# A change to a kernel

A Trainium2 kernel in raw Bass. Each change is traced through the code before it is run; then its result is given, and at the end why.

## The inputs

From the reference program:

~~~python
D_MODEL = 1024
BATCH = 1
SEQ = 512
DEPTH = 2
CTX_LEN = 256
GRID_W = 64
HEAD_DIM = 64
N_MIXERS = 4
GROUP_WIDTH = D_MODEL // N_MIXERS
GROUP_HEADS = GROUP_WIDTH // HEAD_DIM
Q_BLOCK = 128
MLA_NOPE = HEAD_DIM
MLA_ROPE = HEAD_DIM // 2
MLA_V = HEAD_DIM
MLA_KV_RANK = D_MODEL // 8
SWA_KV_HEADS = GROUP_HEADS // 2
SWA_WINDOW = 128
SWA_BLOCK = 128
NA_KH = 8
NA_KW = 16
NA_QB_W = 16
NA_KB_W = NA_QB_W + NA_KW
RET_CHUNK = 128
PEER_HEADS = 8
PEER_NKEYS = 128
PEER_EXPERTS = PEER_NKEYS * PEER_NKEYS
PEER_TOPK = 16
PEER_DKEY = 256
PEER_TOKEN_BLOCK = 128
ADA_CHUNKS = 6
ROPE_BASE = 10000.0
EPS = 1e-6
NEG_INF = -1e30
IN_SPLITS = (
    GROUP_HEADS * (MLA_NOPE + MLA_ROPE),
    MLA_KV_RANK,
    MLA_ROPE,
    GROUP_HEADS * HEAD_DIM,
    SWA_KV_HEADS * HEAD_DIM,
    SWA_KV_HEADS * HEAD_DIM,
    GROUP_WIDTH,
    GROUP_WIDTH,
    GROUP_WIDTH,
    GROUP_WIDTH,
    GROUP_WIDTH,
    GROUP_WIDTH,
    GROUP_WIDTH,
    GROUP_WIDTH,
)
def setup_inputs(seed: int = 0) -> dict:
    key = jax.random.key(seed)
    ks = jax.random.split(key, 26)
    f32 = jnp.float32
    L, D, H = DEPTH, D_MODEL, GROUP_HEADS
    nrm = lambda k, shape, s: jax.random.normal(k, shape, f32) * s
    gain = lambda k, shape: 1.0 + 0.02 * jax.random.normal(k, shape, f32)
    decay0 = jnp.asarray(np.log(2.0 ** (5 + np.arange(H)) - 1.0), f32)
    return {
        "x": nrm(ks[0], (BATCH, SEQ, D), 1.0),
        "c": nrm(ks[1], (BATCH, D), 1.0),
        "ctx": nrm(ks[2], (BATCH, CTX_LEN, D), 1.0),
        "c_ctx": nrm(ks[3], (D,), 1.0),
        "ada_w": nrm(ks[4], (L, D, ADA_CHUNKS * D), 0.5 * D ** -0.5),
        "ada_b": nrm(ks[5], (L, ADA_CHUNKS * D), 0.01),
        "norm_mix_g": gain(ks[6], (L, D)),
        "w_in": nrm(ks[7], (L, D, IN_WIDTH), D ** -0.5),
        "mla_kv_norm_g": gain(ks[8], (L, MLA_KV_RANK)),
        "mla_w_ukv": nrm(ks[9], (L, MLA_KV_RANK, H * (MLA_NOPE + MLA_V)), MLA_KV_RANK ** -0.5),
        "swa_sink": nrm(ks[10], (L, H), 0.5),
        "na_rpb": nrm(ks[11], (L, H, 2 * NA_KH - 1, 2 * NA_KW - 1), 0.1),
        "ret_decay_f": decay0 + nrm(ks[12], (L, H), 0.1),
        "ret_decay_b": decay0 + nrm(ks[13], (L, H), 0.1),
        "ret_gn_f": gain(ks[14], (L, GROUP_WIDTH)),
        "ret_gn_b": gain(ks[15], (L, GROUP_WIDTH)),
        "mix_beta": gain(ks[16], (L, D)),
        "w_out": nrm(ks[17], (L, D, D), D ** -0.5),
        "norm_ffn_g": gain(ks[18], (L, D)),
        "peer_wq": nrm(ks[19], (L, D, PEER_HEADS * PEER_DKEY), D ** -0.5),
        "peer_k1": nrm(ks[20], (L, PEER_NKEYS, PEER_DKEY // 2), (PEER_DKEY // 2) ** -0.5),
        "peer_k2": nrm(ks[21], (L, PEER_NKEYS, PEER_DKEY // 2), (PEER_DKEY // 2) ** -0.5),
        "peer_u": nrm(ks[22], (L, PEER_EXPERTS, D), D ** -0.5),
        "peer_v": nrm(ks[23], (L, PEER_EXPERTS, D), 0.5),
        "final_norm_g": gain(ks[24], (D,)),
    }
def setup_inputs(seed=0):
    import zlib
    import numpy as np
    out = dict(_drawn_inputs(seed))
    spreads = {}
    factors = {'ada_b': 2.798,
     'norm_mix_g': 4.054,
     'mla_kv_norm_g': 8.0,
     'swa_sink': 8.0,
     'na_rpb': 8.0,
     'ret_gn_f': 7.492,
     'ret_gn_b': 7.307,
     'mix_beta': 5.813,
     'norm_ffn_g': 24.704,
     'final_norm_g': 8.216}
    for name, (base, spread) in spreads.items():
        noise = np.random.default_rng([zlib.crc32(name.encode()), seed]).standard_normal(out[name].shape)
        drawn = base * np.exp(spread * noise) if base else spread * noise
        out[name] = jnp.asarray(drawn.astype(out[name].dtype))
    for name, factor in factors.items():
        out[name] = (out[name] * factor).astype(out[name].dtype)
    return out
~~~

## The kernel

This version passes the check below. Parts that the changes do not touch are left out, as marked.

~~~python
from contextlib import ExitStack
import numpy as np
import concourse.bass as bass
from concourse import mybir
F32 = mybir.dt.float32
U32 = mybir.dt.uint32
ALU = mybir.AluOpType
ACT = mybir.ActivationFunctionType
AX = mybir.AxisListType.X
P = 128
D = 1024
KD = D // P
LAYERS = 2
NCTX, NLAT = 256, 512
TILES = (NCTX + NLAT) // P
CT = NCTX // P
TOK = NCTX + NLAT
HEADS, HD = 4, 64
# ... lines 19 to 29 left out
ADA_CHUNKS = 6 * D // CH
MOD_FIRST = 4
MOD_BEFORE_FFN = ((7, 8), (9,), (), (), (), ())
MOD_EARLY = (2, 5, 7, 10)
MOD_BETWEEN = ((4, 5, 6), (7,), (8,), (9,), (10,), (11,))
PH, NKEYS, TOPK = 8, 128, 16
SLOTS = PH * TOPK
# ... lines 37 to 45 left out
BATCH = 2
# ... lines 47 to 49 left out
def na_mask():
    out = np.zeros((4, P, ROWS, 32), np.float32)
    p = np.arange(P)
    for j, cb in enumerate(col_starts()):
# ... lines 54 to 97 left out
        before = self.n
# ... lines 99 to 103 left out
def attention_items(kind, layer):
    items = []
    for t in range(CT if layer == LAYERS - 1 else 0, TILES):
# ... lines 107 to 118 left out
def first_layer_counts():
    c = {}
    for value, names in (
        (TILES, "c0 c0r c1 c1r c4 c4e c5 c5d c5e ckn ckr cks kd qe qt rke rkt sqe sqt u vme vmm "
                "ge gx gr gv oc inner osq pfb rg rm ro ry rye ryt topk stg xa xf"),
# ... lines 124 to 132 left out
        (16 * 2, "nt rtab gt gt2"),
# ... lines 134 to 149 left out
def att_base(kind, layer):
    per = [HEADS * TILES, HEADS * (TILES - CT)]
    return 3 * per[0] * layer + ("mla", "swa", "na").index(kind) * per[layer]
def nb_(which, layer):
    return 2 * TILES * layer + TILES * which
def width(spans):
    return sum(w for _, w in spans)
def build(nc, a, out):
    ctx = ExitStack()
    with ctx:
# ... lines 160 to 162 left out
        def S(name):
            if name not in sems:
                sems[name] = ctx.enter_context(nc.semaphore(name))
            return sems[name]
        xs = sb("xs", [P, TILES, D])
        hT = sb("hT", [P, KD, TOK])
        yT = sb("yT", [P, KD, TOK])
        wring = sb("wring", [P, WRING, GROUP_K, CH])
        ident = sb("ident", [P, P])
# ... lines 172 to 183 left out
        eps = sb("eps", [P, 1])
        ones = sb("ones", [P, 2])
        stat = sb("stat", [P, 4, 8])
# ... lines 187 to 189 left out
        ps = ctx.enter_context(nc.psum_tensor("ps", [P, 8, 512], F32))
# ... lines 191 to 211 left out
        rq = view(0, [2, TOK]); rk = view(6 * K, [2, TOK]); rkr = view(12 * K, [TILES, GW])
# ... lines 213 to 217 left out
        gates = view(42 * K, [2, D]); hrow = view(62 * K, [2, D]); junk = view(70 * K, [D])
# ... lines 219 to 223 left out
        uvr = view(0, [UVRING, 2 * D])
# ... lines 225 to 232 left out
        mod_late = tuple(hflat[:, i * D:(i + 1) * D].rearrange("p (a b) -> p a b", b=CH) for i in range(2))
        def mod_place(M, c):
            rows, bias = (mrow, adab) if M == 0 else mod_early if c < MOD_EARLY[-1] else mod_late
            return rows[:, c % 2, :], bias[:, c % 2, :]
        h2 = yT[:, :, :].rearrange("p a b -> p (a b)").rearrange("p (t d) -> p t d", d=D)
        norm_tables = ((h2[:, 0:4, :], h2[:, 4, :]), (view(0, [4, D]), view(16 * K, [D])))
        xt = hflat[:, 0:D]; gjunk = hflat[:, D:2 * D]; gtab = hflat[:, 2 * D:4 * D].rearrange("p (a b) -> p a b", b=D)
        dg = hflat[:, 4 * D:5 * D].rearrange("p (a b) -> p a b", b=P)
        small = hflat[:, 5 * D:6 * D]
# ... lines 242 to 249 left out
        def B(name, layer):
            return counts[name] if layer else 0
        scores_d = nc.dram_tensor("scores", (TILES, P, 2 * PH, NKEYS), F32, kind="Internal").ap()
        mods = nc.dram_tensor("mods", (LAYERS, 2, 6 * D), F32, kind="Internal").ap()
        block = ctx.enter_context(nc.Block())
        LAST = LAYERS - 1
        first_out = [0, CT]
        @block.sync
        def _(sp):
# ... lines 259 to 279 left out
            sp.dma_start(ident[:, :], a["c_ident"]).then_inc(S("in"), 16)
            sp.dma_start(xs[:, 0:CT, :], a["ctx"].rearrange("(t p) d -> p t d", p=P)).then_inc(S("in"), 16)
            sp.dma_start(xs[:, CT:TILES, :], a["x"].rearrange("(t p) d -> p t d", p=P)).then_inc(S("in"), 16)
# ... lines 283 to 289 left out
            for L in range(LAYERS):
                made = TILES - first_out[L]
                stream = [(a["w_in"][L], col, name, count, split) for col, name, count, split in (
                    (C_QCKV, "c0", TILES, True), (C_SWA, "c1", TILES, True), (C_NAQK, "c2", 4, False),
                    (C_NAV_RQ, "c3", 4, False), (C_RKV, "c4", TILES, True), (C_GATE, "c5", made, True))]
                after = {}
                if L < LAST:
# ... lines 297 to 300 left out
                for i, chunk in enumerate(stream):
# ... lines 302 to 304 left out
                if L < LAST:
# ... lines 306 to 313 left out
            for t in range(TILES - CT):
                sp.wait_ge(S("fin"), t + 1)
                sp.dma_start(out[t * P:(t + 1) * P, :], xs[:, CT + t, :]).then_inc(S("out"), 16)
            sp.wait_ge(S("out"), 16 * (TILES - CT))
        @block.tensor
        def _(pe):
# ... lines 320 to 328 left out
            def rows_chunk(L, tiles, ready, between=None, ctx_from=0, free=None):
                for half in range(2):
                    g = take(1)
                    for kk in range(GROUP_K):
                        k = half * GROUP_K + kk
                        for i, t in enumerate(tiles):
                            if k == 0 and free:
                                pe.wait_ge(free[0], free[1] + i + 1)
                            c0 = ctx_from if L == LAST and t < CT else 0
                            m = pe.matmul(ps[:, t, c0:CH], hT_or_y[0][:, k, t * P:(t + 1) * P],
                                          wring[:, g % WRING, kk, c0:CH], start=(k == 0), stop=(k == KD - 1))
                            if k == KD - 1 and t != tiles[-1]:
                                m.then_inc(ready, 1)
                    if half == 0:
                        m.then_inc(S("w_half"), 1)
                        if between:
                            between()
                m.then_inc(ready, 1)
            hT_or_y = [hT]
            for L in range(LAYERS):
# ... lines 349 to 362 left out
                if L:
                    pe.wait_ge(S("layer"), L)
# ... lines 365 to 368 left out
                def norm_transposes(tag, tiles, rows, between=None):
                    for i, t in enumerate(tiles):
# ... lines 371 to 375 left out
                        for k in range(KD):
                            m = pe.transpose(ps[:, 2 * (i % 2) + k // 4, (k % 4) * P:(k % 4 + 1) * P],
                                             rows(i, t)[:, k * P:(k + 1) * P], ident[:, :])
# ... lines 379 to 389 left out
                rows_chunk(L, range(TILES), S("c0"), ctx_from=384)
                pe.wait_ge(S("kre"), B("kre", L) + 1)
                for t in range(lo, TILES):
# ... lines 393 to 397 left out
                    for h in range(HEADS):
                        m = pe.transpose(ps[0:MLA_QK, 6 + t % 2, h * P:(h + 1) * P],
                                         prow[:, t % 3, h * MLA_QK:(h + 1) * MLA_QK], ident[:, :])
# ... lines 401 to 403 left out
                for t in range(TILES):
                    m = pe.transpose(ps[0:MLA_QK, 6 + t // 4, (t % 4) * P:(t % 4 + 1) * P], krrow[:, t, :], ident[:, :])
                m.then_inc(S("krt"), 1)
                pe.wait_ge(S("ckn"), B("ckn", L) + TILES)
                for t in range(TILES):
                    m = pe.transpose(ps[:, 4 + t // 4, (t % 4) * P:(t % 4 + 1) * P], ckv[:, t, :], ident[:, :])
# ... lines 410 to 427 left out
                rows_chunk(L, range(TILES), S("c1"), ctx_from=GW)
                for t in range(TILES):
# ... lines 430 to 434 left out
                    for b in range(2 if t >= lo else 0):
                        pe.transpose(ps[:, 6 + t % 2, b * P:(b + 1) * P],
                                     prow[:, t % 3, b * P:(b + 1) * P],
                                     ident[:, :])
                    pe.transpose(ps[:, 6 + t % 2, 2 * P:3 * P], prow[:, t % 3, GW:GW + P],
                                 ident[:, :]).then_inc(S("sqt"), 1)
                pe.wait_ge(S("sqe"), B("sqe", L) + TILES)
                def attention(kind):
# ... lines 443 to 470 left out
                    def turn(i):
# ... lines 472 to 475 left out
                        for b in range(w // P):
                            m = pe.transpose(ps[:, 4 + b // 4, (b % 4) * P:(b % 4 + 1) * P],
                                             pr[:, i % 2, b * P:(b + 1) * P], ident[:, :])
                        m.then_inc(S("a_t"), 1)
                    def values(i):
# ... lines 481 to 499 left out
                        for b, v in enumerate(rows):
# ... lines 501 to 503 left out
                    def turn_y(j):
                        pe.wait_ge(S("a_y"), ab + HEADS * (j + 1))
                        for b in range(2):
                            m = pe.transpose(ps[:, 7, b * P:(b + 1) * P], yr[:, j % 2, b * P:(b + 1) * P], ident[:, :])
# ... lines 508 to 530 left out
                for b in range(4):
                    if b % 2 == 0:
                        g = take(1)
                    for k in range(KD):
                        m = pe.matmul(ps[:, b, :], by_columns(g)[:, k, b % 2 * P:(b % 2 + 1) * P], hT[:, k, NCTX:TOK], start=(k == 0), stop=(k == KD - 1))
                    for k in range(KD if lo == 0 or b < 2 else 0):
                        m = pe.matmul(ps[:, 4 + b, 0:NCTX], by_columns(g)[:, k, b % 2 * P:(b % 2 + 1) * P],
                                      hT[:, k, 0:NCTX], start=(k == 0), stop=(k == KD - 1))
                    m.then_inc(S("c3"), 1)
                pe.wait_ge(S("c3e"), B("c3e", L) + 4)
                for v in range(9):
                    if v >= 2:
                        pe.wait_ge(S("vne"), B("vne", L) + v - 1)
                    first = v * P if v < CT else NCTX + HD * (v - CT)
                    for b in range(2):
                        m = pe.transpose(ps[:, 6 + v % 2, b * P:(b + 1) * P], pr[:, b, first:first + P], ident[:, :])
                    m.then_inc(S("vnt"), 1)
# ... lines 548 to 569 stand in the diff
                                          rv[:, t, b * P:(b + 1) * P], start=True, stop=True)
                    m.then_inc(S("u"), 1)
                if L < LAST:
                    modulation(L + 1, range(MOD_EARLY[0], MOD_EARLY[1]))
                    pe.wait_ge(S("mrow"), B("mrow", L + 1) + MOD_EARLY[1])
                pe.wait_ge(S("st"), B("st", L) + 1)
                pe.wait_ge(S("qd"), B("qd", L) + 4)
                def turn_out(j):
                    pe.wait_ge(S("ry"), B("ry", L) + j + 1)
                    if j >= 2:
                        pe.wait_ge(S("rye"), B("rye", L) + j - 1)
                    for b in range(2):
                        m = pe.transpose(ps[:, 6 + j % 2, b * P:(b + 1) * P], on[:, j % 3, b * P:(b + 1) * P], ident[:, :])
                    m.then_inc(S("ryt"), 1)
                for i in range(n + 1):
                    if i < n:
                        t = tiles[i]
# ... lines 587 to 616 left out
                rows_chunk(L, tiles, S("op"), last_outputs)
                if L < LAST:
                    modulation(L + 1, range(MOD_EARLY[1], MOD_EARLY[2]))
                rows_chunk(L, tiles, S("op"), free=(S("og"), B("og", L)))
                hT_or_y[0] = hT
                pe.wait_ge(S("og"), B("og", L) + 2 * len(tiles))
                norm_transposes(1, tiles, lambda i, t: h2[:, t, :],
                                None if L == LAST else lambda i: modulation(L + 1, MOD_BEFORE_FFN[i]))
# ... lines 625 to 652 left out
                                  qTb[:, j % 2, t * P:(t + 1) * P], keysT[:, j % 2, :], start=True, stop=True)
                m.then_inc(S("fs"), 1)
                if L < LAST:
                    pe.wait_ge(S("fse"), B("fse", L) + 2 * PH)
                    modulation(L + 1, range(MOD_EARLY[3], ADA_CHUNKS))
                pe.wait_ge(S("fse"), B("fse", L) + 2 * PH)
                with pe.Fori(0, len(tiles)) as i:
                    pe.wait_ge(S("stg"), B("stg", L) + i + 1)
                    for s in range(SLOTS):
                        pe.wait_ge(S("dg"), B("dg", L) + SLOTS * i + s + 1)
                        for h in range(2):
                            m = pe.matmul(ps[:, h, :], dg[:, s % 8, :], uvr[:, s % UVRING, D + 512 * h:D + 512 * h + 512],
                                          start=(s == 0), stop=(s == SLOTS - 1))
                        m.then_inc(S("em"), 1)
        @block.scalar
        def _(act):
# ... lines 669 to 674 stand in the diff
                tiles = list(range(lo, TILES))
                if L:
                    act.wait_ge(S("layer"), L)
                def load_bias(M, c):
                    act.dma_start(mod_place(M, c)[1][0:1, :], a["ada_b"][M:M + 1, c * CH:(c + 1) * CH]).then_inc(S(f"ab{c % 2}"), 16)
                def modulation(M, chunks, end):
                    for c in chunks:
                        act.wait_ge(S("mps"), B("mps", M) + c + 1)
                        if c + 2 < end:
                            load_bias(M, c + 2)
                        if c >= 2:
                            act.wait_ge(S(f"ms{c % 2}"), B(f"ms{c % 2}", M) + 16 * (c // 2))
                        nc.scalar.activation(mod_place(M, c)[0][0:2, :], ps[0:2, 6 + c % 2, :], ACT.Copy).then_inc(S("mrow"), 1)
                        act.wait_ge(S("mrow"), B("mrow", M) + c + 1)
                        act.dma_start(mods[M, :, c * CH:(c + 1) * CH], mod_place(M, c)[0][0:2, :]).then_inc(S(f"ms{c % 2}"), 16)
                def squares(tag, tiles):
                    act.wait_ge(S("eps"), 1)
                    for i, t in enumerate(tiles):
                        if tag:
                            act.wait_ge(S("xo"), B("xo", L) + len(tiles) + i + 1)
                        nc.scalar.activation(junk, xs[:, t, :], ACT.Square, accum_out=stat[:, 0, t:t + 1]).then_inc(S("n_sq"), 1)
                        act.wait_ge(S("n_sq"), nb_(tag, L) + i + 1)
                        nc.scalar.activation(stat[:, 1, t:t + 1], stat[:, 0, t:t + 1], ACT.Sqrt, scale=1.0 / D, bias=eps[:, 0:1]).then_inc(S("n_rt"), 1)
                def load_tables(M, tag, chunks):
# ... lines 699 to 701 left out
                    for s in range(2):
                        for w, c in ((0, 3 * tag + 1), (1, 3 * tag)):
                            act.dma_start(tabs[:, 2 * s + w, :], mods[M, s:s + 1, c * D:(c + 1) * D].partition_broadcast(P).rearrange("a b c -> a (b c)")).then_inc(S("n_tab"), 16)
                    g = a["norm_ffn_g"] if tag else a["norm_mix_g"]
                    act.dma_start(gain, g[M:M + 1, :].partition_broadcast(P).rearrange("a b c -> a (b c)")).then_inc(S("n_tab"), 16)
# ... lines 707 to 713 left out
                def norm(tag, tiles, between=None):
                    for i, t in enumerate(tiles):
# ... lines 716 to 749 left out
                nc.scalar.activation(stat[:, 1, 0:TILES], stat[:, 0, 0:TILES], ACT.Sqrt, scale=1.0 / P, bias=eps[:, 0:1]).then_inc(S("ckq"), 1)
# ... lines 751 to 756 left out
                def sq_out(t):
                    act.wait_ge(S("sqt"), B("sqt", L) + t + 1)
                    if t >= lo:
                        nc.scalar.activation(sq[:, :, t * P:(t + 1) * P], ps[:, 6 + t % 2, 0:2 * P].rearrange("p (b q) -> p b q", q=P), ACT.Copy, scale=0.125)
# ... lines 761 to 775 left out
                def attention(kind):
# ... lines 777 to 779 left out
                    def y_out(j):
# ... lines 781 to 783 left out
                        for b in range(2):
# ... lines 785 to 791 left out
                            m = nc.scalar.activation(dst, src, ACT.Copy, scale=beta[:, kb + b:kb + b + 1])
                        m.then_inc(S("a_ye"), 1)
                    for i in range(N + 3):
                        if i < N:
# ... lines 796 to 800 left out
                            if kind == "swa":
                                nc.scalar.activation(att[:, 3, c:c + 1], smallw[:, items[i][1]:items[i][1] + 1], ACT.Exp, bias=att[:, 1, c:c + 1])
                            nc.scalar.activation(pr[:, i % 2, 0:w], ps[:, 2 * (i % 2):2 * (i % 2) + 2, :].rearrange("p a b -> p (a b)")[:, 0:w],
                                                 ACT.Exp, scale=MLA_SCALE if kind == "mla" else 1.0,
                                                 bias=att[:, 1, c:c + 1], accum_out=att[:, 2, c:c + 1]).then_inc(S("a_exp"), 1)
# ... lines 806 to 811 left out
                for b in range(4):
                    act.wait_ge(S("c2"), B("c2", L) + b + 1)
                    dst, s = (nq, 0.125) if b < 2 else (nk, 1.0)
                    m = nc.scalar.activation(by_strip(dst[:, b % 2, NCTX:TOK]), ps[:, b, :].rearrange("p (r s c) -> p r s c", r=ROWS, c=8), ACT.Copy, scale=s)
                    if lo == 0 or b >= 2:
                        m = nc.scalar.activation(dst[:, b % 2, 0:NCTX], ps[:, 4 + b, 0:NCTX], ACT.Copy, scale=s)
# ... lines 818 to 832 left out
                for t in range(TILES):
                    act.wait_ge(S("c4"), B("c4", L) + t + 1)
                    nc.scalar.activation(rkr[:, t, :], ps[:, t, 0:GW], ACT.Copy, scale=0.125)
                    nc.scalar.activation(rv[:, t, :], ps[:, t, GW:2 * GW], ACT.Copy).then_inc(S("c4e"), 1)
                dec = smallw[:, 4:16]
                act.wait_ge(S("dabs"), B("dabs", L) + 1)
                nc.scalar.activation(rsm[:, 12:24], rsm[:, 0:12], ACT.Exp, scale=-1.0).then_inc(S("dex"), 1)
                act.wait_ge(S("dex"), B("dex", L) + 1)
                nc.scalar.activation(rsm[:, 24:36], rsm[:, 12:24], ACT.Ln, bias=1.0).then_inc(S("dln"), 1)
                act.wait_ge(S("lg"), B("lg", L) + 1)
                nc.scalar.activation(rsm[:, 56:64], rsm[:, 48:56], ACT.Exp).then_inc(S("kd8"), 1)
                nc.scalar.activation(rsm[:, 0:4], rsm[:, 44:48], ACT.Exp, scale=float(P)).then_inc(S("cd"), 1)
                act.wait_ge(S("rtab"), B("rtab", L) + 32)
                for d in range(2):
                    for h in range(HEADS):
                        c = 36 + 4 * d + h
                        nc.scalar.activation(dt_[:, d, h, :], rtab[:, d, :], ACT.Exp, scale=rsm[:, c:c + 1]).then_inc(S("dt"), 1)
                for b in range(2):
                    for d in range(2):
                        c = 44 + 2 * b + d
                        nc.scalar.activation(qdt[:, b, d, :], ptab[:, d * P:(d + 1) * P], ACT.Exp, scale=rsm[:, c:c + 1]).then_inc(S("qdt"), 1)
                for t in range(TILES):
                    act.wait_ge(S("rkt"), B("rkt", L) + t + 1)
                    nc.scalar.activation(rk[:, :, t * P:(t + 1) * P], ps[:, 6 + t % 2, 0:2 * P].rearrange("p (b q) -> p b q", q=P), ACT.Copy).then_inc(S("rke"), 1)
                if L < LAST:
                    load_bias(L + 1, 0)
                    load_bias(L + 1, 1)
                for i, t in enumerate(tiles):
                    act.wait_ge(S("c5"), B("c5", L) + i + 1)
                    nc.scalar.activation(gate[:, t, :], ps[:, t, :], ACT.Silu).then_inc(S("c5e"), 1)
                if L < LAST:
                    modulation(L + 1, range(0, MOD_EARLY[1]), MOD_EARLY[3])
                for j in range(len(tiles) + 4):
                    if j < len(tiles):
# ... lines 867 to 869 left out
                        nc.scalar.activation(osq, on[:, j % 3, :], ACT.Square).then_inc(S("osq"), 1)
                    if 1 <= j <= len(tiles):
                        act.wait_ge(S("gv"), B("gv", L) + j)
                        nc.scalar.activation(rsm[:, 20:28], rsm[:, 12:20], ACT.Sqrt, scale=1.0 / HD, bias=eps[:, 0:1]).then_inc(S("gr"), 1)
                    if j >= 4:
                        q, t = j - 4, tiles[j - 4]
                        act.wait_ge(S("ryt"), B("ryt", L) + q + 1)
                        for b in range(2):
                            m = nc.scalar.activation(yT[:, 6 + b, t * P:(t + 1) * P], ps[:, 6 + q % 2, b * P:(b + 1) * P], ACT.Copy, scale=beta[:, 6 + b:7 + b])
                        m.then_inc(S("rye"), 1)
                for s in range(2):
                    act.dma_start(gates[:, s, :], mods[L, s:s + 1, 2 * D:3 * D].partition_broadcast(P).rearrange("a b c -> a (b c)")).then_inc(S("gt"), 16)
                load_tables(L, 1, ADA_CHUNKS)
                if L < LAST:
                    modulation(L + 1, range(MOD_EARLY[1], MOD_EARLY[2]), MOD_EARLY[3])
                squares(1, tiles)
                norm(1, tiles, None if L == LAST else lambda i: modulation(L + 1, MOD_BEFORE_FFN[i], MOD_EARLY[3]))
                def store_scores(j):
                    act.wait_ge(S("fse"), B("fse", L) + j + 1)
                    act.dma_start(scores_d[lo:TILES, :, j, :].rearrange("t p n -> p t n"),
                                  stage[:, j % 2, lo * P:TOK].rearrange("p (t n) -> p t n", n=NKEYS)).then_inc(S(f"sd{j % 2}"), 16)
                for j in range(2 * PH):
                    if j >= 2:
                        store_scores(j - 2)
                    act.wait_ge(S("fq"), B("fq", L) + j + 1)
                    if j >= 2:
                        act.wait_ge(S("fs"), B("fs", L) + j - 1)
                    if lo == 0:
                        nc.scalar.activation(qTb[:, j % 2, 0:NCTX], ps[:, 2 * (j % 2) + 1, 0:256], ACT.Copy)
                    nc.scalar.activation(qTb[:, j % 2, NCTX:TOK], ps[:, 2 * (j % 2), :], ACT.Copy).then_inc(S("fqe"), 1)
# ... lines 900 to 906 stand in the diff
                    modulation(L + 1, range(MOD_EARLY[3], ADA_CHUNKS), ADA_CHUNKS)
                act.wait_ge(S("gx"), B("gx", L) + 1)
                nc.scalar.activation(gx[:, 1, :], gx[:, 0, :], ACT.Exp).then_inc(S("ge"), 1)
                def expert_gelus(i, ahead):
                    for q in range(SLOTS // BATCH):
                        act.wait_ge(S("dot"), B("dot", L) + (SLOTS // BATCH) * i + q + 1)
                        nc.scalar.activation(agel[:, q * BATCH:(q + 1) * BATCH], adot[:, q * BATCH:(q + 1) * BATCH], ACT.Gelu).then_inc(S("gel"), 1)
                        if ahead and q == GATES_AT:
                            act.wait_ge(S("gx"), B("gx", L) + i + 2)
                            nc.scalar.activation(gx[:, 1, :], gx[:, 0, :], ACT.Exp).then_inc(S("ge"), 1)
                with act.Fori(0, len(tiles) - 1) as i:
                    expert_gelus(i, True)
# ... lines 919 to 930 stand in the diff
            link.own = S("max_steps")
            v.memset(ones[:, :], 1.0)
            v.memset(eps[:, :], EPS).then_inc(S("eps"), 1)
            v.wait_ge(S("ce"), 1)
# ... lines 935 to 940 stand in the diff
                tiles = list(range(lo, TILES))
                def scale_tables(M, tag):
                    v.wait_ge(S("n_tab"), 16 * 5 * (2 * M + tag + 1))
                    tabs, gain = norm_tables[tag]
                    for s in range(2):
                        m = v.scalar_tensor_tensor(tabs[:, 2 * s, :], tabs[:, 2 * s, :], 1.0, gain, ALU.add, ALU.mult)
                    m.then_inc(S("n_scale"), 1)
                def norm(tag, tiles, rows, free):
                    v.wait_ge(S("n_scale"), 2 * L + tag + 1)
                    tabs, gain = norm_tables[tag]
                    for i, t in enumerate(tiles):
                        s = 0 if t < CT else 1
                        r = rows(i, t)
                        v.wait_ge(S("n_rt"), nb_(tag, L) + i + 1)
                        link(v.reciprocal(stat[:, 2, t:t + 1], stat[:, 1, t:t + 1]))
                        if free and i >= 2:
                            v.wait_ge(S("n_ht"), nb_(tag, L) + i - 1)
                        link(v.scalar_tensor_tensor(r, xs[:, t, :], stat[:, 2, t:t + 1], tabs[:, 2 * s, :], ALU.mult, ALU.mult))
# ... lines 959 to 963 left out
                def rope(x1, x2, cos, sin, tmp):
                    v.tensor_tensor(tmp[0], x1, cos, ALU.mult)
                    v.tensor_tensor(tmp[1], x2, sin, ALU.mult)
                    v.tensor_tensor(tmp[2], x1, sin, ALU.mult)
                    link(v.tensor_tensor(tmp[3], x2, cos, ALU.mult))
# ... lines 969 to 977 left out
                for t in range(TILES):
                    v.wait_ge(S("ckr"), B("ckr", L) + t + 1)
                    v.tensor_tensor_reduce(pT[:, 0, 0:P], ckv[:, t, :], ckv[:, t, :], 1.0, 0.0, ALU.mult, ALU.add, stat[:, 0, t:t + 1]).then_inc(S("cks"), 1)
                    v.wait_ge(S("cks"), B("cks", L) + t + 1)
                    if t >= CT:
                        v.wait_ge(S("c0r"), B("c0r", L) + t - lo + 1)
                        xq = prow[:, t % 3, 0:384].rearrange("p (h q) -> p h q", q=MLA_QK)[:, :, HD:MLA_QK].rearrange("p h (x r q) -> p h x r q", x=2, r=2)
                        bc = [rope16[:, t - CT, w, :, :].unsqueeze(1).to_broadcast([P, HEADS, 2, 8]) for w in range(2)]
                        tmp = pr[:, 0, 0:256].rearrange("p (i t x q) -> p i t x q", i=4, t=4, x=2)
                        rope(xq[:, :, :, 0, :], xq[:, :, :, 1, :], bc[0], bc[1], [tmp[:, i] for i in range(4)]).then_inc(S("rope"), 1)
# ... lines 988 to 990 left out
                link(v.reciprocal(stat[:, 2, 0:TILES], stat[:, 1, 0:TILES]))
                for t in range(TILES):
                    v.scalar_tensor_tensor(ckv[:, t, :], ckv[:, t, :], stat[:, 2, t:t + 1], gkv[:, :], ALU.mult, ALU.mult).then_inc(S("ckn"), 1)
# ... lines 994 to 996 left out
                for t in range(CT, TILES):
                    v.wait_ge(S("c1r"), B("c1r", L) + t + 1)
                    xq = prow[:, t % 3, 0:384].rearrange("p (h x r q) -> p h x r q", h=6, x=2, r=2)
                    bc = [rope32[:, t - CT, w, :, :].unsqueeze(1).to_broadcast([P, 6, 2, 16]) for w in range(2)]
                    tmp = pr[:, 0, 0:768].rearrange("p (i t x q) -> p i t x q", i=4, t=6, x=2)
                    rope(xq[:, :, :, 0, :], xq[:, :, :, 1, :], bc[0], bc[1], [tmp[:, i] for i in range(4)]).then_inc(S("rop2"), 1)
                    v.wait_ge(S("rop2"), B("rop2", L) + t - CT + 1)
                def attention(kind):
# ... lines 1005 to 1007 left out
                    for i in range(N + 2):
                        if i < N:
# ... lines 1010 to 1024 left out
                            if kind == "swa":
                                v.tensor_scalar(att[:, 1, c:c + 1], att[:, 0, c:c + 1], smallw[:, h:h + 1], -1.0, ALU.max, ALU.mult).then_inc(S("a_nm"), 1)
                            else:
                                v.tensor_scalar(att[:, 1, c:c + 1], att[:, 0, c:c + 1], -MLA_SCALE if kind == "mla" else -1.0, None, ALU.mult).then_inc(S("a_nm"), 1)
# ... lines 1029 to 1035 left out
                        if i >= 2:
# ... lines 1037 to 1044 left out
                            link(v.reciprocal(att[:, 5, c:c + 1], total))
# ... lines 1046 to 1048 left out
                            v.tensor_scalar(yr[:, g % 2, h * HD:(h + 1) * HD], ps[:, 6 + j % 2, 0:HD],
                                            att[:, 5, c:c + 1], None, ALU.mult).then_inc(S("a_y"), 1)
# ... lines 1051 to 1053 left out
                link(v.tensor_scalar(rsm[:, 12:24], smallw[:, 4:16], -1.0, None, ALU.mult))
# ... lines 1055 to 1058 left out
                v.tensor_tensor(rsm[:, 48:56], rsm[:, 36:44], ptab[:, 2 * P:2 * P + 8], ALU.mult).then_inc(S("lg"), 1)
                for i in range(8):
                    d, h = i // 4, i % 4
                    v.wait_ge(S("dt"), B("dt", L) + i + 1)
                    v.tensor_tensor(dt_[:, d, h, :], dt_[:, d, h, :], rtab[:, 2 + d, :], ALU.mult).then_inc(S("dtm"), 1)
                for i in range(4):
                    b, d = i // 2, i % 2
                    v.wait_ge(S("qdt"), B("qdt", L) + i + 1)
                    v.tensor_tensor(qd[:, b, d, lo * P:TOK].rearrange("p (t q) -> p t q", q=P), rq[:, b, lo * P:TOK].rearrange("p (t q) -> p t q", q=P),
                                    qdt[:, b, d, :].unsqueeze(1).to_broadcast([P, TILES - lo, P]), ALU.mult).then_inc(S("qd"), 1)
                v.wait_ge(S("kd8"), B("kd8", L) + 1)
                v.wait_ge(S("rtab"), B("rtab", L) + 32)
                for t in range(TILES):
                    v.wait_ge(S("c4e"), B("c4e", L) + t + 1)
                    for d in range(2):
                        m = v.tensor_tensor(kd[:, t, d, :].rearrange("p (h e) -> p h e", e=HD), rkr[:, t, :].rearrange("p (h e) -> p h e", e=HD),
                                            rsm[:, 56 + 4 * d:60 + 4 * d].unsqueeze(2).to_broadcast([P, HEADS, HD]), ALU.mult)
# ... lines 1076 to 1078 left out
                for step in range(TILES - 1):
                    for d, order in ((0, [0, 1, 2, 3, 4, 5]), (1, [1, 0, 5, 4, 3, 2])):
                        was, now = order[step], order[step + 1]
                        v.wait_ge(S("u"), B("u", L) + (TILES if d else was + 1))
                        for b in range(2):
                            c = 2 * b + d
                            for r0 in (0, HD):
                                last = v.scalar_tensor_tensor(st[r0:r0 + HD, now, c, r0:r0 + HD], st[r0:r0 + HD, was, c, r0:r0 + HD], rsm[r0:r0 + HD, c:c + 1],
                                                              ps[r0:r0 + HD, was, c * P + r0:c * P + r0 + HD], ALU.mult, ALU.add)
# ... lines 1088 to 1090 left out
                for j in range(n + 3):
                    if j < n:
# ... lines 1093 to 1095 left out
                        for d in range(2):
                            m = v.tensor_tensor(pfb[:, j % 2, d, :].rearrange("p (b w q) -> p b w q", b=2, w=2),
                                                ps[:, 2 * (j % 2):2 * (j % 2) + 2, 0:2 * P].rearrange("p w (b q) -> p b w q", b=2),
                                                dt_[:, d, :, :].rearrange("p (b w) q -> p b w q", w=2), ALU.mult)
                        m.then_inc(S("pfb"), 1)
                    if 1 <= j <= n:
# ... lines 1102 to 1109 left out
                        link(v.tensor_scalar(rsm[:, 4:12], rsm[:, 4:12], 1.0 / HD, None, ALU.mult))
                        v.tensor_tensor(on[:, q % 3, :].rearrange("p (g e) -> p g e", e=HD), po,
                                        rsm[:, 4:12].unsqueeze(2).to_broadcast([P, 8, HD]), ALU.subtract).then_inc(S("oc"), 1)
                    if j >= 3:
# ... lines 1114 to 1117 left out
                        link(v.reciprocal(rsm[:, 28:36], rsm[:, 20:28]))
                        o = on[:, q % 3, :].rearrange("p (g e) -> p g e", e=HD)
                        v.tensor_tensor(o, o, rsm[:, 28:36].unsqueeze(2).to_broadcast([P, 8, HD]), ALU.mult).then_inc(S("rm"), 1)
# ... lines 1121 to 1126 left out
                for c in range(2):
                    for i, t in enumerate(tiles):
# ... lines 1129 to 1131 left out
                        v.tensor_tensor(hrow[:, q % 2, 0:CH], ps[:, t, :], gates[:, s, c * CH:(c + 1) * CH], ALU.mult).then_inc(S("og"), 1)
                        v.wait_ge(S("og"), B("og", L) + q + 1)
                        v.tensor_tensor(xs[:, t, c * CH:(c + 1) * CH], xs[:, t, c * CH:(c + 1) * CH], hrow[:, q % 2, 0:CH], ALU.add).then_inc(S("xo"), 1)
# ... lines 1135 to 1150 left out
                def choose_pairs(top, idxn, h):
# ... lines 1152 to 1163 left out
                    for w in range(2):
                        link(v.tensor_tensor(oh, pabf[:, w, :].unsqueeze(2).to_broadcast([P, TOPK, TOPK]),
                                             iota[:, :].unsqueeze(1).to_broadcast([P, TOPK, TOPK]), ALU.is_equal))
                        link(v.tensor_tensor(oh, oh, i12f[:, w, :].unsqueeze(1).to_broadcast([P, TOPK, TOPK]), ALU.mult))
                        link(v.reduce_sum(sel[:, w, :], oh, AX))
                    link(v.tensor_scalar(sel[:, 0, :], sel[:, 0, :], float(NKEYS), float(L * EXPERTS), ALU.mult, ALU.add))
                    return v.tensor_tensor(idxn[:, h, :], sel[:, 0, :], sel[:, 1, :], ALU.add)
                def gates_ahead(n_):
# ... lines 1172 to 1175 left out
                    link(v.reciprocal(gs[:, 1, :], gs[:, 0, :]))
                    link(v.tensor_tensor(gx[:, 0, :].rearrange("p (h k) -> p h k", k=TOPK), g3, gs[:, 1, :].unsqueeze(2).to_broadcast([P, PH, TOPK]), ALU.mult))
# ... lines 1178 to 1180 left out
                for j in range(2 * PH):
                    v.wait_ge(S("fs"), B("fs", L) + j + 1)
                    if j == 2 * PH - 1:
                        if L < LAST:
# ... lines 1185 to 1201 left out
                if L < LAST:
                    for q in range(2):
                        v.wait_ge(S(f"ms{q}"), B(f"ms{q}", L + 1) + 16 * (ADA_CHUNKS // 2))
                NQ = SLOTS // BATCH
                def tile_body(i, s, ahead, last_one=False):
# ... lines 1207 to 1210 left out
                    def diagonals(q):
                        v.wait_ge(S("gel"), B("gel", L) + NQ * i + q + 1)
                        for s_ in range(q * BATCH, (q + 1) * BATCH):
                            if s_ >= 8:
                                v.wait_ge(S("em"), B("em", L) + SLOTS * i + s_ - 7)
                            v.tensor_scalar(dg[:, s_ % 8, :], ident[:, :], agel[:, s_:s_ + 1], gstage[:, s_:s_ + 1], ALU.mult, ALU.mult).then_inc(S("dg"), 1)
                    for q in range(NQ):
                        if ahead and q == CHOOSE_FROM:
                            v.wait_ge(S("sl"), B("sl", L) + 16 * i + 16)
                        for s_ in range(q * BATCH, (q + 1) * BATCH):
                            uses = slot_uses(s_ % UVRING)
                            v.wait_ge(S(f"uv{s_ % UVRING}"), B(f"uv{s_ % UVRING}", L) + 16 * uses * i + 16 * (s_ // UVRING + 1))
                            m = v.tensor_tensor_reduce(uvr[:, s_ % UVRING, 0:D], xt, uvr[:, s_ % UVRING, 0:D], 1.0, 0.0, ALU.mult, ALU.add, adot[:, s_:s_ + 1])
                        m.then_inc(S("dot"), 1)
                        if q:
                            diagonals(q - 1)
                        step = (q - CHOOSE_FROM) // CHOOSE_EVERY
                        h, part = step // 3, step % 3
                        if ahead and (q - CHOOSE_FROM) % CHOOSE_EVERY == 0 and 0 <= h < PH and part < 2:
                            choose_keys(lambda w: scn[:, 2 * h + w, :], (part,))
                        if ahead and (q - CHOOSE_FROM) % CHOOSE_EVERY == 0 and 0 <= h < PH and part == 2:
                            last = choose_pairs(top, idxn, h)
                            if h < PH - 1:
                                link.then_max(last)
# ... lines 1235 to 1242 stand in the diff
                        indices_out(idxn)
                    diagonals(NQ - 1)
                    v.wait_ge(S("em"), B("em", L) + SLOTS * i + SLOTS)
                    v.wait_ge(S("gt2"), B("gt2", L) + 32)
                    gj = gjunk.rearrange("p (a b) -> p a b", b=512)
                    v.tensor_tensor(gj, ps[:, 0:2, :], gtab[:, s, :].rearrange("p (a b) -> p a b", b=512), ALU.mult).then_inc(S("xa"), 1)
                    v.wait_ge(S("xa"), B("xa", L) + i + 1)
                    xrow = xs[:, bass.ds(t, 1), :].rearrange("p a b -> p (a b)")
                    v.tensor_tensor(xrow, xrow, gjunk, ALU.add).then_inc(S("xf"), 1)
                    v.wait_ge(S("xf"), B("xf", L) + i + 1)
                if lo == 0:
                    for i in link.loop(0, CT, CHOOSE_STEPS * PH + 2):
                        tile_body(i, 0, True)
                for i in link.loop(CT - lo, len(tiles) - 1, CHOOSE_STEPS * PH + 2):
# ... lines 1257 to 1267 stand in the diff
                n = f"_{L}"
                lo = first_out[L]
                if L:
                    g.wait_ge(S("layer"), L)
                sm = S("small")
                def bc(src, k=P):
                    return src.partition_broadcast(k).rearrange("a b c -> a (b c)")
                g.dma_start(wkr[:, :, :], a["w_in"][L].rearrange("(k p) n -> p k n", p=P)[:, :, C_KR:C_KR + 32]).then_inc(sm, 16)
                g.dma_start(wukv[:, :], a["mla_w_ukv"][L]).then_inc(sm, 16)
                g.dma_start(keysT[:, :, :], a["keys"][L].rearrange("w d n -> d w n")).then_inc(sm, 16)
                g.dma_start(gkv[:, :], bc(a["mla_kv_norm_g"][L:L + 1, :])).then_inc(sm, 16)
                g.dma_start(beta[:, :], a["mix_beta"][L]).then_inc(sm, 16)
                g.dma_start(smallw[:, 0:4], bc(a["swa_sink"][L:L + 1, :])).then_inc(sm, 16)
                g.dma_start(smallw[:, 4:12], bc(a["decay_rows"][L:L + 1, :])).then_inc(sm, 16)
                g.dma_start(smallw[:, 12:16], a["decay_cols"][L]).then_inc(sm, 16)
                g.wait_ge(S("kte"), B("kte", L) + 1)
# ... lines 1284 to 1301 left out
                g.dma_start(gn, bc(a["ret_gn"][L:L + 1, :])).then_inc(S("rtab"), 16)
                g.dma_start(rtab.rearrange("p a b -> p (a b)"), a["c_ret"]).then_inc(S("rtab"), 16)
                g.wait_ge(S("rtab"), B("rtab", L) + 32)
                for i in range(TILES - lo):
                    g.wait_ge(S("c5e"), B("c5e", L) + i + 1)
                    g.tensor_tensor(gate[:, i + lo, :], gate[:, i + lo, :], gn, ALU.mult).then_inc(S("c5d"), 1)
                g.wait_ge(S("c5d"), B("c5d", L) + TILES - lo)
                for i in range(TILES - lo):
                    o = on[:, i % 3, :]
                    g.wait_ge(S("rm"), B("rm", L) + i + 1)
                    g.tensor_tensor(o, o, gate[:, i + lo, :], ALU.mult).then_inc(S("rg"), 1)
                    g.wait_ge(S("rg"), B("rg", L) + i + 1)
                    g.tensor_tensor(o[:, 0:GW], o[:, 0:GW], o[:, GW:2 * GW], ALU.add).then_inc(S("ry"), 1)
                def gathers(i, first):
                    g.wait_ge(S("istg"), B("istg", L) + (1 if first else i + 2))
                    g.sem_inc(S("asked"), 1)
                    for s in range(SLOTS):
                        if first and s == (PH - 1) * TOPK:
                            g.wait_ge(S("istg"), B("istg", L) + 2)
                            g.sem_inc(S("asked"), 1)
                        if s >= UVRING or not first:
                            used = s - UVRING if s >= UVRING else s + UVRING * (slot_uses(s) - 1) - SLOTS
                            g.wait_ge(S("em"), B("em", L) + SLOTS * i + used + 1)
                            g.sem_inc(S("asked"), 1)
                        g.indirect_dma_start(uvr[:, s % UVRING, :], None, a["uv"],
                                             bass.IndirectOffsetOnAxis(ap=istage[:, s:s + 1], axis=0)).then_inc(S(f"uv{s % UVRING}"), 16)
# ... lines 1328 to 1335 stand in the diff
    L = LAYERS
    p = {}
    p["x"] = x["x"][0]
    p["ctx"] = x["ctx"][0]
    p["c"] = np.stack([x["c_ctx"], x["c"][0]]).reshape(2, KD, P).transpose(2, 1, 0)
    for name in ("ada_w", "ada_b", "norm_mix_g", "w_in", "mla_kv_norm_g", "mla_w_ukv", "swa_sink", "w_out", "norm_ffn_g", "peer_wq"):
        p[name] = x[name]
    q = np.arange(P)
    dr = np.arange(ROWS)[None, :] - (q // 8 % ROWS)[:, None] + ROWS - 1
    dc = np.clip(np.arange(NA_PITCH)[None, :] - 16 - (8 * (q // HD) + q % 8)[:, None] + 15, 0, 30)
    rpb = x["na_rpb"][:, :, dr[:, :, None], dc[:, None, :]]
    p["rpb"] = rpb.transpose(0, 2, 1, 3, 4).reshape(L, P, HEADS * ROWS * NA_PITCH)
    p["decay_rows"] = np.concatenate([x["ret_decay_f"], x["ret_decay_b"]], 1)
    both = np.stack([x["ret_decay_f"], x["ret_decay_b"]], 2).reshape(L, 2, 2, 2)
    p["decay_cols"] = np.repeat(both.transpose(0, 2, 1, 3), HD, axis=1).reshape(L, P, 4)
    p["ret_gn"] = np.concatenate([x["ret_gn_f"], x["ret_gn_b"]], 1)
    p["mix_beta"] = x["mix_beta"].reshape(L, KD, P).transpose(0, 2, 1)
    p["keys"] = np.stack([x["peer_k1"], x["peer_k2"]], 1).transpose(0, 1, 3, 2)
    p["uv"] = np.concatenate([x["peer_u"], x["peer_v"]], 2).reshape(L * EXPERTS, 2 * D)
    p["final_norm_g"] = x["final_norm_g"][None]
    p.update(constants())
    return {k: np.ascontiguousarray(v) for k, v in p.items()}
def program(nc, p):
    a = {k: nc.dram_tensor(f"in_{k}_dram", v.shape, mybir.dt.from_np(v.dtype), kind="ExternalInput").ap() for k, v in p.items()}
    out = nc.dram_tensor(_KERNEL_OUT, (NLAT, D), F32, kind="ExternalOutput").ap()
    build(nc, a, out)
def kernel(**inputs):
# ... lines 1363 to 1368 left out
    return r.results[0][_KERNEL_OUT].reshape(1, NLAT, D)
~~~

## The check

Each version is built for the chip and then run in the instruction-level simulator with its race detector on. The run must end, and the outputs must be finite and agree with the reference within bounds. A version can fail by a data race, a semaphore race, a deadlock, NaN or inf, wrong values, a read of memory that it has not written, or a refusal by the build. The simulator fills memory that was never written with NaN and refuses most reads of bytes that still belong to an earlier tile.

## Change 1, to the kernel above

~~~diff
--- before.py
+++ after.py
@@ -548,22 +548,24 @@
                 pe.wait_ge(S("vne"), B("vne", L) + 9)
                 attention("na")
                 rows_chunk(L, range(TILES), S("c4"))
-                pe.wait_ge(S("c4e"), B("c4e", L) + TILES)
-                for t in range(TILES):
-                    if t >= 2:
-                        pe.wait_ge(S("rke"), B("rke", L) + t - 1)
-                    for b in range(2):
-                        m = pe.transpose(ps[:, 6 + t % 2, b * P:(b + 1) * P], rkr[:, t, b * P:(b + 1) * P], ident[:, :])
-                    m.then_inc(S("rkt"), 1)
+                def turn_keys():
+                    pe.wait_ge(S("c4e"), B("c4e", L) + TILES)
+                    for t in range(TILES):
+                        if t >= 2:
+                            pe.wait_ge(S("rke"), B("rke", L) + t - 1)
+                        for b in range(2):
+                            m = pe.transpose(ps[:, 6 + t % 2, b * P:(b + 1) * P], rkr[:, t, b * P:(b + 1) * P], ident[:, :])
+                        m.then_inc(S("rkt"), 1)
                 tiles = list(range(lo, TILES))
                 n = len(tiles)
-                rows_chunk(L, tiles, S("c5"))
+                rows_chunk(L, tiles, S("c5"), turn_keys, free=(S("c4e"), B("c4e", L) + lo))
                 pe.wait_ge(S("rke"), B("rke", L) + TILES)
                 if L < LAST:
                     modulation(L + 1, range(0, MOD_EARLY[0]))
-                pe.wait_ge(S("c5e"), B("c5e", L) + n)
                 for t in range(TILES):
                     pe.wait_ge(S("kd"), B("kd", L) + t + 1)
+                    if t >= lo:
+                        pe.wait_ge(S("c5e"), B("c5e", L) + t - lo + 1)
                     for b in range(2):
                         for d in range(2):
                             m = pe.matmul(ps[:, t, (2 * b + d) * P:(2 * b + d + 1) * P], kd[:, t, d, b * P:(b + 1) * P],
@@ -669,6 +671,12 @@
             link = Chain(act, S("act"))
             act.wait_ge(S("c_in"), 16)
             nc.scalar.activation(cE[:, :, :], cT[:, :, :], ACT.Exp, scale=-1.0).then_inc(S("ce"), 1)
+            def last_squares(t):
+                i = t - CT
+                act.wait_ge(S("xf"), B("xf", LAST) + (i + 1 if t == TILES - 1 else TILES - 1 - CT))
+                nc.scalar.activation(gjunk, xs[:, t, :], ACT.Square, accum_out=stat[:, 0, t:t + 1]).then_inc(S("fsq"), 1)
+                act.wait_ge(S("fsq"), i + 1)
+                nc.scalar.activation(stat[:, 1, t:t + 1], stat[:, 0, t:t + 1], ACT.Sqrt, scale=1.0 / D, bias=eps[:, 0:1]).then_inc(S("frt"), 1)
             for L in range(LAYERS):
                 n = f"_{L}"
                 lo = first_out[L]
@@ -900,7 +908,8 @@
                 store_scores(2 * PH - 2)
                 store_scores(2 * PH - 1)
                 for s in range(2):
-                    act.dma_start(gtab[:, s, :], mods[L, s:s + 1, 5 * D:6 * D].partition_broadcast(P).rearrange("a b c -> a (b c)")).then_inc(S("gt2"), 16)
+                    row = a["final_norm_g"] if L == LAST and s == 0 else mods[L, s:s + 1, 5 * D:6 * D]
+                    act.dma_start(gtab[:, s, :], row.partition_broadcast(P).rearrange("a b c -> a (b c)")).then_inc(S("gt2"), 16)
                 if L < LAST:
                     load_bias(L + 1, MOD_EARLY[3])
                     load_bias(L + 1, MOD_EARLY[3] + 1)
@@ -919,12 +928,11 @@
                 if L < LAST:
                     act.wait_ge(S("stg"), B("stg", L) + len(tiles))
                     load_tables(L + 1, 0, ADA_CHUNKS)
+                if L == LAST:
+                    for t in range(CT, TILES - 1):
+                        last_squares(t)
                 expert_gelus(len(tiles) - 1, False)
-            for i, t in enumerate(tiles):
-                act.wait_ge(S("layer"), LAYERS)
-                nc.scalar.activation(gjunk, xs[:, t, :], ACT.Square, accum_out=stat[:, 0, t:t + 1]).then_inc(S("fsq"), 1)
-                act.wait_ge(S("fsq"), i + 1)
-            nc.scalar.activation(stat[:, 1, CT:TILES], stat[:, 0, CT:TILES], ACT.Sqrt, scale=1.0 / D, bias=eps[:, 0:1]).then_inc(S("frt"), 1)
+            last_squares(TILES - 1)
         @block.vector
         def _(v):
             link = Chain(v, S("dve"))
@@ -935,6 +943,10 @@
             link(v.tensor_scalar(cE[:, :, :], cE[:, :, :], 1.0, None, ALU.add))
             link(v.reciprocal(cE[:, :, :], cE[:, :, :]))
             v.tensor_tensor(cT[:, :, :], cT[:, :, :], cE[:, :, :], ALU.mult).then_inc(S("silu"), 1)
+            def last_norm(t):
+                v.wait_ge(S("frt"), t - CT + 1)
+                link(v.reciprocal(stat[:, 2, t:t + 1], stat[:, 1, t:t + 1]))
+                v.scalar_tensor_tensor(xs[:, t, :], xs[:, t, :], stat[:, 2, t:t + 1], gtab[:, 0, :], ALU.mult, ALU.mult).then_inc(S("fin"), 1)
             for L in range(LAYERS):
                 n = f"_{L}"
                 lo = first_out[L]
@@ -1235,8 +1247,12 @@
                             else:
                                 last.then_inc(S("topk"), 1)
                                 v.wait_ge(S("topk"), B("topk", L) + i + 2)
-                        if L < LAST and last_one and q == NQ // 2:
+                        if last_one and L < LAST and q == NQ // 2:
                             scale_tables(L + 1, 0)
+                        if last_one and L == LAST and q == NQ // 2:
+                            v.wait_ge(S("gt2"), B("gt2", L) + 32)
+                            for t_ in range(CT, TILES - 1):
+                                last_norm(t_)
                         if ahead and q == GATES_AT + 1:
                             gates_ahead(i + 1)
                     if ahead:
@@ -1257,11 +1273,7 @@
                     tile_body(i, 1, True)
                 tile_body(len(tiles) - 1, 1, False, last_one=True)
                 v.sem_inc(S("layer"), 1)
-            v.wait_ge(S("frt"), 1)
-            v.wait_ge(S("fg"), 16)
-            link(v.reciprocal(stat[:, 2, CT:TILES], stat[:, 1, CT:TILES]))
-            for t in range(CT, TILES):
-                v.scalar_tensor_tensor(xs[:, t, :], xs[:, t, :], stat[:, 2, t:t + 1], gtab[:, 0, :], ALU.mult, ALU.mult).then_inc(S("fin"), 1)
+            last_norm(TILES - 1)
         @block.gpsimd
         def _(g):
             for L in range(LAYERS):
@@ -1328,8 +1340,6 @@
                 gathers(0, True)
                 with g.Fori(1, TILES - lo) as i:
                     gathers(i, False)
-            g.wait_ge(S("layer"), LAYERS)
-            g.dma_start(gtab[:, 0, :], bc(a["final_norm_g"])).then_inc(S("fg"), 16)
 _KERNEL_OUT = "out_0_dram"
 def laid_out(inputs):
     x = {k: np.asarray(v) for k, v in inputs.items()}
~~~

### Trace

1. The diff, in order.
 - Tensor, keys: the `rkr` transposes (banks 6 and 7, `rkt`/`rke`) move into `turn_keys`, which is passed as `between` to the `c5` chunk (banks `lo`..5). That chunk gains `free=(S("c4e"), B+lo)`.
 - Tensor, `u`: the single wait `c5e >= B+n` becomes one wait per tile, for `t >= lo`.
 - Scalar: adds `last_squares(t)`: `xf`, `gjunk`, `stat` rows 0 and 1, `fsq`, `frt`.
 - Scalar: `gtab[:, 0]` in the last layer takes `final_norm_g`, on `gt2`.
 - Scalar: tiles 2..4 are squared before the last `expert_gelus`; tile 5 after it.
 - Vector: adds `last_norm(t)`; called for tiles 2..4 at `q == NQ // 2` of the last body, and for tile 5 at the end.
 - Vector: the old tail with its waits `frt >= 1` and `fg >= 16` goes.
 - GpSimd: the `layer` wait and the `fg` load go.

2. Does the `c5` chunk overwrite a bank that still holds `c4` output? The wait at `k == 0` is `free[1] + i + 1`, with `t = lo + i`. In layer 0, t=0 waits 1, t=3 waits 4, t=5 waits 6. In layer 1 `c4e` has base 6 and `lo`=2: t=2 waits 6+2+0+1=9, t=5 waits 12. ScalarE puts `c4e` on the `rv` copy of tile t, behind the `rkr` copy of the same bank; the Trainium skill calls its queue strict FIFO. So count t+1 covers both reads of bank t. Later k values reuse the same bank. Closed.

3. What does the middle call break? Half 0 does k=0..3, the last matmul takes `w_half`, then `turn_keys` runs, then `take(1)` and k=4..7. The groups in banks 2..5 (0..5 in layer 0) are open while transposes write banks 6 and 7. The skill makes a zero region one 2 KiB bank, so a transposing write in bank 6 clears nothing in banks 0..5. `m` in `turn_keys` is its own local, so the final `m.then_inc(ready, 1)` still lands on the k=7 matmul of the last tile. Argument order: `turn_keys` is the fourth positional, `between`. Closed.

4. Are banks 6 and 7 free for the transposes? `turn_keys` still begins with `c4e >= B+TILES`, the same guard before the same writes as formerly, and ScalarE reaches `c4e` only after its attention work. VectorE's reads of 6 and 7 in attention end in `a_y`, for which `turn_y` waits. For t=2 the wait is `rke >= B+1`, t=3 waits B+2, t=5 waits B+4: the bank two tiles back is drained. `modulation` into 6 and 7 comes after `rke >= B+TILES`. Closed.

5. Can the middle call deadlock? Order on ScalarE: `c4e` copies, decay tables (waits `dabs`, `lg`, `rtab`), the `rke` loop, and only then `c5`. None of the printed waits before `rke` asks for `c5` or for the second half of it. VectorE's `qd` and `kd` work waits `qdt`, `kd8`, `rtab`, `c4e`, none of them behind `c5`. Weight loading by the sync engine is in left-out lines; the PE hands over `w_half` earlier than before and takes groups in the same order. No cycle in what is printed.

6. The `u` matmuls write all of bank t. Layer 0, t=0: `kd >= 1`, `c5e >= 1`; t=5: `c5e >= 6`. Layer 1: t=0 and 1 have no `c5e` wait. What was in banks 0 and 1? `c4` output, since `c5` covers only tiles 2..5; it was read by `c4e`, which the PE awaited in full in `turn_keys`. t=2 waits `c5e` 6+1, t=5 waits 6+4=10, the full count. ScalarE may read bank 5 for `Silu` while the PE writes bank 0: different banks. VectorE's first state step for `d`=0 waits `u >= was+1`, so it reads bank 0 while the PE is elsewhere. By the end of the loop all `c5e` counts have been met, as later banks need. Closed.

7. Final norm, ScalarE. `xf` has base 6 in layer 1. Tiles 2, 3, 4 wait 6+3=9; tile 5 waits 6+4=10. `xf` is raised once per body by the VectorE add into `xrow`; value 9 means bodies i=0,1,2, that is tiles 2,3,4, are added. Right rows. `fsq` is awaited at 1,2,3,4 before each `Sqrt` reads `stat[:, 0, t]`, so no accumulator value is read stale.

8. Is `gjunk` contested? It is `hflat[:, D:2*D]`, where VectorE writes `gj` and reads it in the add. At `xf >= 9` the add of body 2 has finished. The next VectorE write is in body 3, after `diagonals(0)` waited `gel`, which ScalarE issues only after `last_squares(4)`, and also after VectorE waited `frt` for tile 4, whose `Sqrt` follows the `fsq` wait. Tile 5's square waits `xf >= 10`, after the last read of `gjunk`. Neighbours `xt` (0:D), `gtab` (2D:4D), `dg` and `small` do not overlap. Closed.

9. Deadlock across the last body? ScalarE sits at `xf >= 9` before the gelus of i=3. Its `Fori(0, 3)` has served i=0..2, all that VectorE and the PE need to end body 2. VectorE in body 3 needs `gel` at `diagonals(0)` after q=1, which comes once the three squares are done, and `frt >= 3` at q=32 (NQ=64), already raised by then. The squares need nothing from body 3. No cycle.

10. `gtab[:, 0]` in the last layer: does anybody need the modulation row there? With `lo`=2 the `s`=0 loop is skipped; the printed bodies pass `s`=1, so only `gtab[:, 1]` multiplies expert output. `p["final_norm_g"]` has shape (1, 1024), the same as `mods[L, s:s+1, 5*D:6*D]`, so the broadcast and rearrange give [128, 1024]. Both DMAs raise `gt2`, and the waits ask for the full 32 above the base of 32, which a partial completion cannot meet. Before q=32 body 3 has no new access. The load is issued where the old row's load was. Closed.

11. VectorE norm: `last_norm(2)` waits `frt >= 1`, tile 4 waits 3, tile 5 waits 4. `frt` follows the `Square` that read `xs[:, t]`, so the in-place write of `xs` has no reader left on ScalarE. `link` separates the reciprocal from the scalar read of `stat[:, 2, t]`. Is `link` usable inside the last body? That body is a static call outside `link.loop`, in the position where the old tail's `link` also stood after loops; the class itself is left out. The last body adds only to `xs[:, 5]`, so normalised rows 2..4 are not touched again.

12. Output: sync waits `fin >= t+1` and sends `xs[:, 2+t]`. `fin` rises in tile order 2,3,4,5 from one FIFO engine. Row 5 is written by VectorE while rows 2..4 are being sent: different bytes. The end waits `out >= 64`, all four.

13. Removed waits: `layer >= LAYERS` on ScalarE is replaced by `xf >= 9` for tiles 2, 3, 4 and by `xf >= 10` for tile 5; on GpSimd it guarded only the `fg` load, which is gone. The `fg` wait left with it. `eps` was awaited in `squares`.

14. Weighing: no fault stands in the printed lines. The riskiest new access is ScalarE's write of `gjunk` between bodies 2 and 3, closed by `act.wait_ge(S("xf"), ...)` at 9 before it and by `v.wait_ge(S("gel"), ...)` after it. Next is the early `c5` write, closed by the `free` wait. What remains is in left-out lines: weight streaming and the chain helper. The forecast is that the version passes.

Verdict before the run: it passes the check (chance of passing: 90 in 100).

### Result

The version passed the check.

## Why change 1 passed

A near version failed with a data race:

~~~text
RaceCondition: Single-core race (core 0)
WRITE(hT) without proper synchronization with prior op WRITE(hT) which is Activation instruction #1324, but this WRITE is only synchronized with Activation instructions through #1321.
Prior Instruction I-8326 : ACT Activation wait:S[xf]>=8 out=[dt.float32@hT_set+1024:[[6144, 128], [1, 1024]], dt.float32@stat_set+3:[[32, 128], [1, 1]]] in=[dt.float32@xs_set+3072:[[6144, 128], [1, 1024]], 0, 1, 0] func=ActivationFunctionType.Square  update:S[fsq]++1
[cut]
~~~

From that version to this one:

~~~diff
--- before.py
+++ after.py
@@ -674,5 +674,5 @@
             def last_squares(t):
                 i = t - CT
-                act.wait_ge(S("xf"), B("xf", LAST) + i + 1)
+                act.wait_ge(S("xf"), B("xf", LAST) + (i + 1 if t == TILES - 1 else TILES - 1 - CT))
                 nc.scalar.activation(gjunk, xs[:, t, :], ACT.Square, accum_out=stat[:, 0, t:t + 1]).then_inc(S("fsq"), 1)
                 act.wait_ge(S("fsq"), i + 1)
~~~

The riskiest access is the scratch write of `last_squares` into `gjunk`, the bytes `hflat[:, D:2 * D]` that VectorE also fills through `gj` in every body and then adds to `xrow`. ScalarE reaches the squares once the gelus of body 2 are issued, while VectorE may still be finishing body 2. The line that keeps them apart is `(i + 1 if t == TILES - 1 else TILES - 1 - CT)`: with base 6, tiles 2, 3 and 4 all wait for `xf >= 9`, so body 2's add has finished, and tile 5 waits for 10. On the other side body 3's `gj` write comes after `gel`, which ScalarE raises behind the three squares.

The near version waited `i + 1`, giving 7, 8 and 9. Its message shows the square of tile 3 (`stat_set+3`) with `wait:S[xf]>=8`, writing `hT_set+1024`, which is `gjunk`. Count 8 says only that body 1 is done, so body 2's `gj` write is unordered with it. The cut message does not print the second writer; it is likely that write. The deciding rule comes from the code: a reused scratch needs its previous user's last access awaited, whichever row is squared.

On a chip. No chip run of this version is shown, and a pass in the simulator leaves that open.

The trace in hindsight. The forecast was right. Step 8 decided it, with the counts of step 7: "At `xf >= 9` the add of body 2 has finished" is exactly what the near version lacked at 7 and 8, and the gelu wait closes the other side. Step 5 rested on left-out weight streaming and step 11 on the left-out chain helper; the passing run settles both for the simulator, and the `c5` overlap of steps 2 to 6 too. The trace did not say what a row-by-row wait would have cost; the near run shows it.

To carry over. When work is moved earlier beside a loop and borrows that loop's scratch buffer, check that its wait covers the last loop body that can still write or read the scratch, beyond the body that produced the row it reads.
